# A change to a kernel

A Trainium2 kernel in Tile. Each change is traced through the code before it is run; then its result is given, and at the end why.

## The inputs

From the reference program:

~~~python
D_MODEL = 1024
BATCH = 1
SEQ = 1024
DEPTH = 2
N_EVEN = (DEPTH + 1) // 2
N_ODD = DEPTH // 2
ALPHA = (2 * DEPTH) ** 0.25
BETA = (8 * DEPTH) ** -0.25
LN_EPS = 1e-5
SC_WIDTH = D_MODEL
SC_KERNEL = 3
SSM_INNER = D_MODEL
SSM_HEADDIM = 64
SSM_HEADS = SSM_INNER // SSM_HEADDIM
SSM_GROUPS = 2
SSM_STATE = 128
SSM_CONV = 4
SSM_CHUNK = 128
SSM_XBC = SSM_INNER + 2 * SSM_GROUPS * SSM_STATE
MIX0_IN = 3 * SC_WIDTH + SSM_INNER + SSM_XBC + SSM_HEADS
MIX0_OUT = SC_WIDTH + SSM_INNER
FOX_HEADS = 16
FOX_HEADDIM = D_MODEL // FOX_HEADS
FOX_WIDTH = FOX_HEADS * FOX_HEADDIM
FOX_IN = 3 * FOX_WIDTH + FOX_HEADS
FOX_BLOCK = 128
D_FF = 2816
FFN_KERNEL = 3
kernel_name = 'hybrid_sconv_ssd_fox_deepnorm'
~~~

The reference program's inputs, by name, type and shape:

~~~text
x: float32 [1, 1024, 1024]
sc_ssm_w_in: float32 [1, 1024, 5648]
sc_conv_w: float32 [1, 3, 1024]
ssm_conv_w: float32 [1, 4, 1536]
ssm_conv_b: float32 [1, 1536]
ssm_dt_bias: float32 [1, 16]
ssm_a_log: float32 [1, 16]
ssm_d: float32 [1, 16]
ssm_norm_g: float32 [1, 1024]
sc_ssm_w_out: float32 [1, 2048, 1024]
fox_w_in: float32 [1, 1024, 3088]
fox_b_f: float32 [1, 16]
fox_w_out: float32 [1, 1024, 1024]
ffn_w_up: float32 [2, 1024, 5632]
ffn_conv_w: float32 [2, 3, 5632]
ffn_conv_b: float32 [2, 5632]
ffn_w_down: float32 [2, 2816, 1024]
ln_mix_g: float32 [2, 1024]
ln_mix_b: float32 [2, 1024]
ln_ffn_g: float32 [2, 1024]
ln_ffn_b: float32 [2, 1024]
~~~

## The kernel

This version passes the check below.

~~~python
import math
from contextlib import ExitStack
import concourse.bass as bass
import concourse.tile as tile
from concourse import mybir
from concourse._compat import with_exitstack
from concourse.masks import make_identity
F32 = mybir.dt.float32
F32R = mybir.dt.float32r
AF = mybir.ActivationFunctionType
ALU = mybir.AluOpType
PSUM = bass.MemoryType.PSUM
DRAM = bass.MemoryType.DRAM
P = 128
L = 1024
D = 1024
NT = L // P
KD = D // P
NH = 16
DFF = 2816
NFF = DFF // P
ALPHA = 4.0 ** 0.25
EPS = 1e-5
GF = 2
GO = 2
MASKED = 1e38
LAG = 1
FILL = 44
class Net:
    def __init__(self, ctx, tc, io):
        self.ctx, self.tc, self.nc, self.io = ctx, tc, tc.nc, io
        pool = lambda name, **k: ctx.enter_context(tc.tile_pool(name=name, **k))
        self.const = pool("const", bufs=1)
        self.xp = pool("xT", bufs=1)
        self.wp = pool("w", bufs=1)
        self.ps = pool("ps", bufs=1, space=PSUM)
        self.mm_next = 0
        self.low_engine = self.nc.vector
        self.dr = pool("dr", bufs=1, space=DRAM)
        self.small = pool("small", bufs=4)
        self.consts()
    def mm_ps(self, among=(0, 1, 2)):
        n = among[self.mm_next % len(among)]
        self.mm_next += len(among) > 1
        return self.ps.tile([P, L], F32, tag=f"mm{n}", name="mm")
    def sm_ps(self):
        return self.ps.tile([P, 512], F32, tag="sm", name="sm", bufs=2)
    def consts(self):
        nc, c, io = self.nc, self.const, self.io
        self.ident = c.tile([P, P], F32, name="ident")
        make_identity(nc, self.ident)
        self.tri = c.tile([P, P], F32, name="tri")
        nc.gpsimd.memset(self.tri, 1.0)
        nc.gpsimd.affine_select(out=self.tri, in_=self.tri, compare_op=ALU.is_ge, fill=0.0,
                                base=0, pattern=[[1, P]], channel_multiplier=-1)
        self.ones = c.tile([P, P], F32, name="ones")
        nc.gpsimd.memset(self.ones, 1.0)
        self.nhalf = c.tile([P, 16], F32, name="nhalf")
        nc.gpsimd.memset(self.nhalf, -0.5)
    def params(self):
        nc, c, io = self.nc, self.const, self.io
        def load(name, shape, src):
            t = c.tile(shape, F32, name=name)
            nc.sync.dma_start(t, src)
            return t
        self.ffn_cw = load("ffn_cw", [P, 2, 44, 3], io["ffn_conv_w"])
        self.ffn_cb = load("ffn_cb", [P, 2, 44], io["ffn_conv_b"])
        self.sc_cw = load("sc_cw", [P, 8, 3], io["sc_conv_w"])
        self.ssm_cw = load("ssm_cw", [P, 12, 4], io["ssm_conv_w"])
        self.ssm_cb = load("ssm_cb", [P, 12], io["ssm_conv_b"])
        self.norm_g = load("norm_g", [P, 8], io["ssm_norm_g"])
        row = lambda a: a.broadcast_to([P, a.shape[-1]])
        self.dt_bias = load("dt_bias", [P, NH], row(io["ssm_dt_bias"]))
        self.a_log = load("a_log", [P, NH], row(io["ssm_a_log"]))
        self.d_skip = load("d_skip", [P, NH], row(io["ssm_d"]))
        self.b_f = load("b_f", [P, NH], row(io["fox_b_f"]))
    def split(self, high, low, src, engine=None):
        self.nc.scalar.copy(high, src)
        (engine or self.nc.vector).tensor_sub(low, src, high.bitcast(F32))
    def weight(self, src, pool=None, bufs=2):
        raw = self.wp.tile([P, D], F32, tag="wraw", name="wraw", bufs=2)
        self.nc.sync.dma_start(raw, src)
        pool = pool or self.wp
        h = pool.tile([P, D], F32R, tag="wh", name="wh", bufs=bufs)
        l = pool.tile([P, D], F32R, tag="wl", name="wl", bufs=bufs)
        self.split(h, l, raw, self.low_engine)
        return h, l
    def new_xT(self):
        self.xh = self.xp.tile([P, KD, L], F32R, tag="xh", name="xh")
        self.xl = self.xp.tile([P, KD, L], F32R, tag="xl", name="xl")
        self.fresh = 3
    def project_steps(self, srcs, among=(0, 1, 2), each=48):
        nc = self.nc
        ws = [src if isinstance(src, tuple) else self.weight(src) for src in srcs]
        ps = [self.mm_ps(among) for _ in srcs]
        steps = [(k, t, n, half) for k in range(KD) for t in range(len(srcs)) for n in range(3) for half in range(2)]
        if len(srcs) == 1 and (self.fresh > 0 or len(among) == 1):
            self.fresh -= 1
            steps.sort(key=lambda s: s[3])
        for i, (k, t, n, half) in enumerate(steps):
            h, l = ws[t]
            w, x = ((h, self.xh), (h, self.xl), (l, self.xh))[n]
            hs = slice(half * 512, half * 512 + 512)
            nc.tensor.matmul(ps[t][:, hs], lhsT=w[:, k * P:(k + 1) * P], rhs=x[:, k, hs],
                             start=(k == 0 and n == 0), stop=(k == KD - 1 and n == 2))
            if i % each == each - 1:
                yield
        return ps
    def project(self, *srcs):
        steps = self.project_steps(srcs)
        while True:
            try:
                next(steps)
            except StopIteration as stop:
                return stop.value if len(srcs) > 1 else stop.value[0]
    def conv(self, out, ps, w, bias=None):
        nc = self.nc
        K = w.shape[-1]
        if bias is None:
            nc.scalar.activation(out, ps, AF.Copy, scale=w[:, K - 1:K])
        else:
            nc.scalar.activation(out, ps, AF.Identity, scale=w[:, K - 1:K], bias=bias)
        for s in range(1, K):
            nc.vector.scalar_tensor_tensor(out=out[:, s:], in0=ps[:, :L - s], scalar=w[:, K - 1 - s:K - s],
                                           in1=out[:, s:], op0=ALU.mult, op1=ALU.add)
    def down(self, ys, ws, evac):
        nc = self.nc
        for i in range(NT):
            ts = slice(i * P, (i + 1) * P)
            ps = self.mm_ps()
            for j, ((yh, yl), (wh, wl)) in enumerate(zip(ys, ws)):
                for n, (y, w) in enumerate(((yh, wh), (yh, wl), (yl, wh))):
                    for half in range(2):
                        hs = slice(half * 512, half * 512 + 512)
                        nc.tensor.matmul(ps[:, hs], lhsT=y[:, ts], rhs=w[:, hs],
                                         start=(j == 0 and n == 0), stop=(j == len(ys) - 1 and n == 2))
            evac(i, ps)
    def log1p_exp_neg_abs(self, x, tmp):
        nc, V = self.nc, self.nc.vector
        e, d, z, p = tmp
        nc.scalar.activation(e, x, AF.Abs)
        nc.scalar.activation(e, e, AF.Exp, scale=-1.0)
        V.tensor_scalar_add(d, e, 2.0)
        V.reciprocal(d, d)
        V.tensor_mul(d, d, e)
        V.tensor_mul(z, d, d)
        V.tensor_scalar_mul(p, z, 1.0 / 17)
        for c in (15, 13, 11, 9, 7, 5, 3):
            V.scalar_tensor_tensor(out=p, in0=p, scalar=1.0 / c, in1=z, op0=ALU.add, op1=ALU.mult)
        V.scalar_tensor_tensor(out=p, in0=p, scalar=1.0, in1=d, op0=ALU.add, op1=ALU.mult)
        return p
    def inv_sqrt(self, out, var, n):
        v = self.small.tile([P, n], F32, tag="isq", name="isq")
        self.nc.vector.tensor_scalar_add(v, var, EPS)
        self.nc.gpsimd.tensor_tensor(out, v, self.nhalf[:, :n], op=ALU.pow)
    def thin_weight(self, src):
        nc = self.nc
        raw = self.wp.tile([P, KD, P], F32, tag="wraw", name="wraw", bufs=2)
        nc.gpsimd.memset(raw, 0.0)
        nc.sync.dma_start(raw[:, :, :NH], src)
        h = self.wp.tile([P, D], F32R, tag="wh", name="wh", bufs=2)
        l = self.wp.tile([P, D], F32R, tag="wl", name="wl", bufs=2)
        self.split(h, l, raw.rearrange("p k c -> p (k c)"))
        return h, l
    def token_major_16(self, ps, t):
        nc = self.nc
        nc.scalar.copy(t[:NH], ps[:NH])
        tp = self.sm_ps()
        for i in range(NT):
            nc.tensor.transpose(tp[:, i * NH:(i + 1) * NH], t[:NH, i * P:(i + 1) * P], self.ident[:NH, :NH])
        return tp
    def ln_params(self, pool, g, b):
        lg = pool.tile([P, D], F32, name="lng")
        lb = pool.tile([P, D], F32, name="lnb")
        self.nc.sync.dma_start(lg, g.broadcast_to([P, D]))
        self.nc.sync.dma_start(lb, b.broadcast_to([P, D]))
        return lg, lb
    def layer_norm(self, r, rsum, lg, lb, junk):
        nc, V = self.nc, self.nc.vector
        t = lambda name: self.small.tile([P, 1], F32, tag=name, name=name)
        nm, sq, rs = t("nm"), t("sq"), t("rs")
        V.tensor_scalar_mul(nm, rsum, -1.0 / D)
        nc.scalar.activation(junk, r, AF.Square, bias=nm, accum_out=sq)
        V.scalar_tensor_tensor(out=r, in0=r, scalar=nm, in1=lg, op0=ALU.add, op1=ALU.mult)
        V.tensor_scalar(sq, sq, 1.0 / D, EPS, op0=ALU.mult, op1=ALU.add)
        nc.gpsimd.tensor_tensor(rs, sq, self.nhalf[:, :1], op=ALU.pow)
        V.scalar_tensor_tensor(out=r, in0=r, scalar=rs, in1=lb, op0=ALU.mult, op1=ALU.add)
    def to_xT(self, i, r):
        nc = self.nc
        ts = slice(i * P, (i + 1) * P)
        for q in range(2):
            ps = self.sm_ps()
            for k in range(4):
                nc.tensor.transpose(ps[:, k * P:(k + 1) * P], r[:, (4 * q + k) * P:(4 * q + k + 1) * P], self.ident)
            ks = slice(4 * q, 4 * q + 4)
            self.split(self.xh[:, ks, ts], self.xl[:, ks, ts], ps.rearrange("p (k t) -> p k t", k=4))
    def ffn(self, layer, r, last):
        nc, tc, io = self.nc, self.tc, self.io
        xh, xl = self.xh, self.xl
        with tc.tile_pool(name=f"ffn{layer}", bufs=1) as fp:
            lg, lb = self.ln_params(fp, io["ln_ffn_g"][layer], io["ln_ffn_b"][layer])
            junk = fp.tile([P, D], F32, tag="ug", name="junk", bufs=4)
            rsum = self.small.tile([P, NT], F32, tag="rsum", name="rsum", bufs=1)
            def up(j):
                t = []
                for c in (j, NFF + j):
                    ps = self.project(io["ffn_w_up"][layer, c])
                    a = fp.tile([P, L], F32, tag="ug", name="ug", bufs=4)
                    self.conv(a, ps, self.ffn_cw[:, layer, c], self.ffn_cb[:, layer, c:c + 1])
                    t.append(a)
                u, g = t
                nc.scalar.activation(g, g, AF.Silu)
                nc.vector.tensor_mul(u, u, g)
                h = fp.tile([P, L], F32R, tag="hh", name="hh", bufs=GF + 2)
                l = fp.tile([P, L], F32R, tag="hl", name="hl", bufs=GF + 2)
                self.split(h, l, u)
                return h, l
            ys = []
            for g in range(0, NFF, GF):
                first, final = g == 0, g + GF == NFF
                while len(ys) < (NFF if g + 2 * GF >= NFF else g + GF + 1):
                    ys.append(up(len(ys)))
                ws = [self.weight(io["ffn_w_down"][layer, j], fp, GF + 1) for j in range(g, g + GF)]
                if final and not last:
                    self.new_xT()
                def evac(i, ps):
                    nc.vector.scalar_tensor_tensor(out=r[i], in0=r[i], scalar=ALPHA if first else 1.0, in1=ps,
                                                   op0=ALU.mult, op1=ALU.add,
                                                   **({"accum_out": rsum[:, i:i + 1]} if final else {}))
                    if final:
                        self.layer_norm(r[i], rsum[:, i:i + 1], lg, lb, junk)
                        if last:
                            nc.sync.dma_start(io["out"][i * P:(i + 1) * P, :], r[i])
                        else:
                            self.to_xT(i, r[i])
                self.down(ys[g:g + GF], ws, evac)
    def mixer0(self):
        nc, tc, io = self.nc, self.tc, self.io
        V = nc.vector
        win = io["sc_ssm_w_in"]
        self.new_xT()
        self.fresh = 0
        first = []
        for k in range(KD):
            if k < 2:
                first.append(self.weight(win[32 + k]))
            raw = self.rp.tile([P, L], F32, tag=f"r{k}", name="xraw")
            nc.sync.dma_start(raw, io["xT"][k])
            self.split(self.xh[:, k, :], self.xl[:, k, :], raw)
        ya_d = self.dr.tile([8, P, L], F32, name="ya_d")
        acs_d = self.dr.tile([P, P], F32, name="acs_d")
        u_d = self.dr.tile([8, P, L], F32, name="u_d")
        with ExitStack() as s1:
            cq = s1.enter_context(tc.tile_pool(name="cq", bufs=1))
            xs = [self.rp.tile([P, D], F32, tag=f"r{c}", name=f"xs{c}") for c in range(NT)]
            with ExitStack() as s2:
                sp = s2.enter_context(tc.tile_pool(name="ssd", bufs=1))
                started = self.project(*first)
                self.params()
                sm = lambda name: sp.tile([P, P], F32, name=name)
                chead = lambda a: a.rearrange("p (c h) -> p c h", h=NH)
                over_c = lambda a: a.unsqueeze(1).broadcast_to([P, NT, NH])
                dps = self.token_major_16(self.project(self.thin_weight(io["sc_ssm_w_dt"])), cq.tile([P, L], F32, tag="cv", name="t16", bufs=2))
                dtr, dt, dta = sm("dtr"), sm("dt"), sm("dta")
                V.tensor_add(chead(dtr), chead(dps[:, :P]), over_c(self.dt_bias))
                lp = self.log1p_exp_neg_abs(dtr, [sm(n) for n in ("e", "d", "z", "p")])
                V.tensor_scalar_max(dtr, dtr, 0.0)
                V.scalar_tensor_tensor(out=dt, in0=lp, scalar=2.0, in1=dtr, op0=ALU.mult, op1=ALU.add)
                ea = self.small.tile([P, NH], F32, tag="ea", name="ea", bufs=1)
                nc.scalar.activation(ea, self.a_log, AF.Exp)
                V.scalar_tensor_tensor(out=chead(dta), in0=chead(dt), scalar=-1.0, in1=over_c(ea),
                                       op0=ALU.mult, op1=ALU.mult)
                aps = self.sm_ps()
                nc.tensor.matmul(aps[:, :P], lhsT=self.tri, rhs=dta, start=True, stop=True)
                acs, eacs, cd, dtd = sm("acs"), sm("eacs"), sm("cd"), sm("dtd")
                V.tensor_copy(acs, aps[:, :P])
                nc.scalar.activation(eacs, aps[:, :P], AF.Exp)
                tps = self.sm_ps()
                nc.tensor.matmul(tps[:, :P], lhsT=self.ones, rhs=dta, start=True, stop=True)
                nc.scalar.activation(cd, tps[:, :P], AF.Exp)
                V.tensor_sub(dtd, tps[:, :P], acs)
                nc.scalar.activation(dtd, dtd, AF.Exp)
                V.tensor_mul(dtd, dtd, dt)
                rps = self.sm_ps()
                nc.tensor.transpose(rps[:, :P], acs, self.ident)
                acsT = sm("acsT")
                V.tensor_copy(acsT, rps[:, :P])
                nc.sync.dma_start(acs_d, acsT)
                bch, cch, btok = [], [], []
                for j in range(12):
                    ps = started[j] if j < 2 else self.project(win[32 + j])
                    if j < 8:
                        a = cq.tile([P, L], F32, tag="cv", name="cv", bufs=2)
                    else:
                        a = sp.tile([P, L], F32, name=f"bc{j}")
                        (bch if j < 10 else cch).append(a)
                    self.conv(a, ps, self.ssm_cw[:, j], self.ssm_cb[:, j:j + 1])
                    nc.scalar.activation(a, a, AF.Silu)
                    if j >= 10:
                        continue
                    if j >= 8:
                        b = sp.tile([P, L], F32, name=f"btok{j - 8}")
                        btok.append(b)
                    for q in range(2):
                        tp = self.sm_ps()
                        for c in range(4):
                            nc.tensor.transpose(tp[:, c * P:(c + 1) * P], a[:, (4 * q + c) * P:(4 * q + c + 1) * P], self.ident)
                        if j >= 8:
                            nc.scalar.copy(b[:, q * 512:q * 512 + 512], tp)
                        else:
                            for c in range(4):
                                nc.scalar.copy(xs[4 * q + c][:, j * P:(j + 1) * P], tp[:, c * P:(c + 1) * P])
                state = [None, None]
                def ssd(c, g):
                    cs = slice(c * P, (c + 1) * P)
                    gs = slice(g * 512, g * 512 + 512)
                    hs = slice(c * NH + g * 8, c * NH + g * 8 + 8)
                    heads = lambda a: a.rearrange("p (h d) -> p h d", h=8)
                    per_head = lambda a, n: a[:, hs].unsqueeze(2).broadcast_to([P, 8, n])
                    xc = xs[c][:, gs]
                    R = sp.tile([P, L], F32, tag="R", name="R", bufs=3)
                    nc.sync.dma_start(R, acs_d[hs, :].rearrange("h t -> (h t)").unsqueeze(0).broadcast_to([P, L]))
                    for h in range(8):
                        V.tensor_scalar(R[:, h * P:(h + 1) * P], R[:, h * P:(h + 1) * P],
                                        acs[:, hs.start + h:hs.start + h + 1], 0.0, op0=ALU.subtract, op1=ALU.min)
                    nc.scalar.activation(R, R, AF.Exp)
                    cps = self.sm_ps()
                    nc.tensor.matmul(cps[:, :P], lhsT=bch[g][:, cs], rhs=cch[g][:, cs], start=True, stop=True)
                    cb = sp.tile([P, P], F32, tag="cb", name="cb", bufs=2)
                    V.tensor_mul(cb, cps[:, :P], self.tri)
                    V.tensor_mul(heads(R), heads(R), cb.unsqueeze(1).broadcast_to([P, 8, P]))
                    xdt = sp.tile([P, 512], F32, tag="xdt", name="xdt", bufs=2)
                    V.tensor_mul(heads(xdt), heads(xc), per_head(dt, 64))
                    yps = self.sm_ps()
                    for h in range(8):
                        nc.tensor.matmul(yps[:, h * 64:(h + 1) * 64], lhsT=R[:, h * P:(h + 1) * P],
                                         rhs=xdt[:, h * 64:(h + 1) * 64], start=True, stop=True)
                    if c < NT - 1:
                        xdd = sp.tile([P, 512], F32, tag="xdd", name="xdd", bufs=2)
                        V.tensor_mul(heads(xdd), heads(xc), per_head(dtd, 64))
                        sps = self.sm_ps()
                        nc.tensor.matmul(sps, lhsT=btok[g][:, cs], rhs=xdd, start=True, stop=True)
                    V.tensor_mul(heads(xc), heads(xc), self.d_skip[:, g * 8:g * 8 + 8].unsqueeze(2).broadcast_to([P, 8, 64]))
                    V.tensor_add(xc, xc, yps)
                    if c > 0:
                        ops = self.sm_ps()
                        nc.tensor.matmul(ops, lhsT=cch[g][:, cs], rhs=state[g], start=True, stop=True)
                        yo = sp.tile([P, 512], F32, tag="yo", name="yo", bufs=2)
                        V.tensor_mul(heads(yo), heads(ops), per_head(eacs, 64))
                        V.tensor_add(xc, xc, yo)
                    if c < NT - 1:
                        S = sp.tile([P, 512], F32, tag=f"S{g}", name=f"S{g}", bufs=2)
                        if c == 0:
                            V.tensor_copy(S, sps)
                        else:
                            V.tensor_mul(heads(S), heads(state[g]), per_head(cd, 64))
                            V.tensor_add(S, S, sps)
                        state[g] = S
                for j in range(8):
                    ps = self.project(win[8 + j])
                    cc = cq.tile([P, L], F32, tag="cv", name="cv", bufs=2)
                    nc.scalar.copy(cc, ps)
                    ps = self.project(win[16 + j])
                    V.tensor_mul(cc, cc, ps)
                    q = cq.tile([P, L], F32, tag="q", name="q", bufs=2)
                    self.conv(q, cc, self.sc_cw[:, j])
                    ps = self.project(win[j])
                    V.tensor_mul(q, q, ps)
                    nc.sync.dma_start(ya_d[j], q)
                    for g in range(2):
                        ssd(j, g)
            qps = self.sm_ps()
            for j in range(8):
                ps = self.project(win[24 + j])
                u = cq.tile([P, L], F32, tag="cv", name="u", bufs=2)
                nc.scalar.activation(u, ps, AF.Silu)
                for q in range(2):
                    tp = self.sm_ps()
                    hs = slice(q * 512, q * 512 + 512)
                    for c in range(4):
                        nc.tensor.transpose(tp[:, c * P:(c + 1) * P], xs[4 * q + c][:, j * P:(j + 1) * P], self.ident)
                    V.tensor_mul(u[:, hs], u[:, hs], tp)
                nc.sync.dma_start(u_d[j], u)
                sq = cq.tile([P, L], F32, tag="q", name="sq", bufs=2)
                nc.scalar.activation(sq, u, AF.Square)
                for i in range(NT):
                    nc.tensor.matmul(qps[:, j * 8 + i:j * 8 + i + 1], lhsT=sq[:, i * P:(i + 1) * P],
                                     rhs=self.ones[:, 0:1], start=True, stop=True)
            ms = self.small.tile([P, 16], F32, tag="ms", name="ms", bufs=1)
            V.tensor_reduce(out=ms.rearrange("p (g i) -> p g i", g=2),
                            in_=qps[:, :64].rearrange("p (g j i) -> p g i j", g=2, j=4),
                            axis=mybir.AxisListType.X, op=ALU.add)
            V.tensor_scalar_mul(ms, ms, 1.0 / 512)
            rstd = self.const.tile([P, 16], F32, name="rstd")
            self.inv_sqrt(rstd, ms, 16)
            r = [self.rp.tile([P, D], F32, tag=f"r{i}", name=f"r{i}") for i in range(NT)]
            for i in range(NT):
                nc.sync.dma_start(r[i], io["x"][i * P:(i + 1) * P, :])
            op = s1.enter_context(tc.tile_pool(name="op", bufs=1))
            lg, lb = self.ln_params(op, io["ln_mix_g"][0], io["ln_mix_b"][0])
            junk = cq.tile([P, D], F32, tag="q", name="junk", bufs=2)
            rsum = self.small.tile([P, NT], F32, tag="rsum", name="rsum", bufs=1)
            for g0 in range(0, 16, GO):
                ys, ws = [], []
                for j in range(g0, g0 + GO):
                    h = op.tile([P, L], F32R, tag="yh", name="yh", bufs=GO + 1)
                    l = op.tile([P, L], F32R, tag="yl", name="yl", bufs=GO + 1)
                    raw = op.tile([P, L], F32, tag="yr", name="yr", bufs=2)
                    nc.sync.dma_start(raw, ya_d[j] if j < 8 else u_d[j - 8])
                    if j < 8:
                        self.split(h, l, raw)
                    else:
                        gcol = self.norm_g[:, j - 8:j - 7]
                        nc.scalar.activation(h, raw, AF.Copy, scale=gcol)
                        V.scalar_tensor_tensor(out=l, in0=raw, scalar=gcol, in1=h.bitcast(F32),
                                               op0=ALU.mult, op1=ALU.subtract)
                    ys.append((h, l))
                    ws.append(self.weight(io["sc_ssm_w_out"][j], op, GO + 1))
                if g0 + GO == 16:
                    self.new_xT()
                def evac(i, ps):
                    if g0 == 0:
                        V.scalar_tensor_tensor(out=r[i], in0=r[i], scalar=ALPHA, in1=ps, op0=ALU.mult, op1=ALU.add)
                    elif g0 < 8:
                        V.tensor_add(r[i], r[i], ps)
                    else:
                        k = (g0 - 8) // 4 * 8 + i
                        V.scalar_tensor_tensor(out=r[i], in0=ps, scalar=rstd[:, k:k + 1], in1=r[i],
                                               op0=ALU.mult, op1=ALU.add,
                                               **({"accum_out": rsum[:, i:i + 1]} if g0 + GO == 16 else {}))
                    if g0 + GO == 16:
                        self.layer_norm(r[i], rsum[:, i:i + 1], lg, lb, junk)
                        self.to_xT(i, r[i])
                self.down(ys, ws, evac)
        return r
    def attention(self, r_in):
        nc, tc, io = self.nc, self.tc, self.io
        V = nc.vector
        win = io["fox_w_in"]
        x_d = self.x_d = self.dr.tile([L, D], F32, name="x_d")
        o_d = self.o_d = self.dr.tile([8, P, L], F32, name="o_d")
        cum_d = self.dr.tile([NH, NT, P], F32, name="cum_d")
        for i in range(NT):
            nc.sync.dma_start(x_d[i * P:(i + 1) * P, :], r_in[i])
        with tc.tile_pool(name="fox", bufs=1) as fp:
            scratch = [t[:, n * P:(n + 1) * P] for t in
                       [self.rp.tile([P, L], F32, tag=f"r{k}", name="scratch") for k in (6, 7)] for n in range(5)]
            tmp = scratch.pop
            mask = tmp()
            nc.gpsimd.memset(mask, 0.0)
            nc.gpsimd.affine_select(out=mask, in_=mask, compare_op=ALU.is_ge, fill=MASKED,
                                    base=0, pattern=[[-1, P]], channel_multiplier=1)
            maskr = fp.tile([P, P], F32R, name="maskr")
            V.tensor_copy(maskr, mask)
            identr = fp.tile([P, P], F32R, name="identr")
            V.tensor_copy(identr, self.ident)
            fps = self.token_major_16(self.project(self.thin_weight(io["fox_w_f"])), self.rp.tile([P, L], F32, tag="r5", name="t16"))
            fl = tmp()
            chead = lambda a: a.rearrange("p (c h) -> p c h", h=NH)
            V.tensor_add(chead(fl), chead(fps[:, :P]), self.b_f.unsqueeze(1).broadcast_to([P, NT, NH]))
            lp = self.log1p_exp_neg_abs(fl, [tmp() for _ in range(4)])
            V.tensor_scalar_min(fl, fl, 0.0)
            lf = tmp()
            V.scalar_tensor_tensor(out=lf, in0=lp, scalar=-2.0, in1=fl, op0=ALU.mult, op1=ALU.add)
            cps = self.sm_ps()
            for i in range(NT):
                for j in range(i + 1):
                    nc.tensor.matmul(cps[:, i * NH:(i + 1) * NH], lhsT=self.tri if j == i else self.ones,
                                     rhs=lf[:, j * NH:(j + 1) * NH], start=(j == 0), stop=(j == i))
            cum = tmp()
            V.tensor_copy(cum, cps[:, :P])
            tps = self.sm_ps()
            nc.tensor.transpose(tps[:, :P], cum, self.ident)
            cumT = tmp()
            V.tensor_copy(cumT, tps[:, :P])
            for i in range(NT):
                nc.sync.dma_start(cum_d[:, i, :], cumT[i * NH:(i + 1) * NH, :])
            half = [slice(0, 512), slice(512, L)]
            sides = [(slice(0, 64), slice(64, P)), (slice(64, P), slice(0, 64))]
            heads = {}
            def qkv(pr):
                pv, = yield from self.project_steps((win[16 + pr],), (0,), 4)
                vc = fp.tile([P, L], F32, tag="vc", name="vc", bufs=1)
                v = fp.tile([P, NT, 2, P], F32R, tag="v", name="v", bufs=2)
                for h in half:
                    nc.scalar.copy(vc[:, h], pv[:, h])
                yield
                tp = self.mm_ps((0,))
                for c in range(NT):
                    nc.tensor.transpose(tp[:, c * P:(c + 1) * P], vc[:, c * P:(c + 1) * P], self.ident)
                tv = tp.rearrange("p (c e d) -> p c e d", c=NT, e=2)
                for e in range(2):
                    self.split(v[:, :, e, 0:64], v[:, :, e, 64:128], tv[:, :, e, :])
                yield
                pk, = yield from self.project_steps((win[8 + pr],), (0,), 4)
                kl = fp.tile([P, L], F32R, tag="kl", name="kl", bufs=2)
                kh = [fp.tile([P, L], F32R, tag="kh", name="kh", bufs=3) for _ in range(2)]
                for h in half:
                    for e, (a, b) in enumerate(sides):
                        self.split(kh[e][a, h], kl[a, h], pk[a, h])
                        nc.scalar.copy(kh[e][b, h], pk[a, h])
                yield
                pq, = yield from self.project_steps((win[pr],), (0,), 4)
                q = [fp.tile([P, L], F32R, tag="q", name="q", bufs=3) for _ in range(2)]
                for h in half:
                    for e, (a, b) in enumerate(sides):
                        nc.scalar.activation(q[e][a, h], pq[a, h], AF.Copy, scale=-0.125)
                        V.scalar_tensor_tensor(out=q[e][b, h], in0=pq[a, h], scalar=-0.125, in1=q[e][a, h].bitcast(F32),
                                               op0=ALU.mult, op1=ALU.subtract)
                heads[pr] = q, kh, kl, v
            ring = {}
            def rotating(name, slots):
                n = ring[name] = ring.get(name, -1) + 1
                pool, tag = slots[n % len(slots)]
                return pool.tile([P, L], F32, tag=tag, name=name)
            bias, probs, out = {}, {}, {}
            def scores(pr, e, i):
                q, kh, kl, _ = heads[pr]
                n = (i + 1) * P
                ts = slice(i * P, n)
                es = slice(e * 64, e * 64 + 64)
                if i == 0:
                    cb = bias[pr, e] = rotating("cb", [(self.rp, "r7"), (fp, "cb1")])
                    nc.sync.dma_start(cb, cum_d[2 * pr + e].rearrange("c t -> (c t)").unsqueeze(0).broadcast_to([P, L]))
                cb = bias[pr, e]
                sps = self.mm_ps((1, 2))
                for m, (a, k) in enumerate(((q[e], kh[e]), (q[e][es], kl[es]))):
                    for b in range(0, n, 512):
                        bs = slice(b, min(b + 512, n))
                        nc.tensor.matmul(sps[:, bs], lhsT=a[:, ts], rhs=k[:, bs], start=(m == 0),
                                         stop=(m == 1 and bs.stop < n))
                nc.tensor.matmul(sps[:, ts], lhsT=identr, rhs=maskr, start=False, stop=True)
                s = probs[pr, e, i] = rotating("s", [(self.rp, "r4"), (self.rp, "r5"), (fp, "s2")])
                mn = self.small.tile([P, 1], F32, tag="mn", name="mn")
                V.tensor_tensor_reduce(out=s[:, :n], in0=sps[:, :n], in1=cb[:, :n], op0=ALU.add,
                                       op1=ALU.min, scale=1.0, scalar=3e38, accum_out=mn)
                sm = self.small.tile([P, 1], F32, tag="sum", name="sum")
                nc.scalar.activation(s[:, :n], s[:, :n], AF.Exp, scale=-1.0, bias=mn, accum_out=sm)
                V.reciprocal(sm, sm)
                V.tensor_scalar_mul(s[:, :n], s[:, :n], sm)
            def weigh(pr, e, i):
                g = i // 2
                if i % 2 == 0:
                    out[pr, e, g] = [self.rp.tile([P, 4, 256], F32R, tag=f"r{n}", name="p") if g % 2 == 0 else
                                     fp.tile([P, 4, 256], F32R, tag="p", name="p", bufs=4)
                                     for n in range(2 * (g // 2 + 1))]
                pt, s = out[pr, e, g], probs.pop((pr, e, i))
                for b in range(0, i + 1, 4):
                    m = min(4, i + 1 - b)
                    tp = self.sm_ps()
                    for c in range(m):
                        nc.tensor.transpose(tp[:, c * P:(c + 1) * P], s[:, (b + c) * P:(b + c + 1) * P], self.ident)
                    tv = tp[:, :m * P].rearrange("p (c t) -> p c t", c=m)
                    cs = slice(i % 2 * P, i % 2 * P + P)
                    self.split(pt[b // 2][:, :m, cs], pt[b // 2 + 1][:, :m, cs], tv)
            def values(pr, e, g):
                v = heads[pr][3]
                pt = out.pop((pr, e, g))
                if (e, g) == (0, 0):
                    out[pr] = self.rp.tile([P, L], F32, tag="r6", name="o")
                o = out[pr]
                ops = self.sm_ps()
                for j in range(2 * g + 2):
                    cs = slice(P if j == 2 * g + 1 else 0, 256)
                    for m in range(2):
                        nc.tensor.matmul(ops[:, cs], lhsT=v[:, j, e, :], rhs=pt[j // 4 * 2 + m][:, j % 4, cs],
                                         start=(j == 0 and m == 0), stop=(j == 2 * g + 1 and m == 1))
                ot = fp.tile([64, 256], F32, tag="ot", name="ot", bufs=2)
                nc.scalar.copy(ot, ops[64:128, :256])
                V.tensor_add(o[e * 64:e * 64 + 64, g * 256:g * 256 + 256], ops[0:64, :256], ot)
                if (e, g) == (1, 3):
                    nc.sync.dma_start(o_d[pr], out.pop(pr))
            for _ in qkv(0):
                pass
            items = [(pr, e, i) for pr in range(8) for e in range(2) for i in range(NT)]
            filler, done, owed = None, 0, 0.0
            for n in range(len(items) + LAG + 1):
                if n < len(items):
                    pr, e, i = items[n]
                    if (e, i) == (0, 0):
                        for _ in filler or ():
                            pass
                        filler = qkv(pr + 1) if pr < 7 else iter(())
                    scores(*items[n])
                    owed += FILL * (i + 1) / 72
                    while owed >= 1:
                        next(filler, None)
                        owed -= 1
                if 0 <= n - LAG < len(items):
                    weigh(*items[n - LAG])
                if n > LAG and items[n - LAG - 1][2] % 2:
                    pr, e, i = items[n - LAG - 1]
                    values(pr, e, i // 2)
    def mixer1_out(self):
        nc, tc, io = self.nc, self.tc, self.io
        V = nc.vector
        x_d, o_d = self.x_d, self.o_d
        r = [self.rp.tile([P, D], F32, tag=f"r{i}", name=f"r{i}") for i in range(NT)]
        for i in range(NT):
            nc.sync.dma_start(r[i], x_d[i * P:(i + 1) * P, :])
        with tc.tile_pool(name="op2", bufs=1) as op:
            lg, lb = self.ln_params(op, io["ln_mix_g"][1], io["ln_mix_b"][1])
            junk = op.tile([P, D], F32, name="junk")
            rsum = self.small.tile([P, NT], F32, tag="rsum", name="rsum", bufs=1)
            for g0 in range(0, 8, GO):
                ys, ws = [], []
                for j in range(g0, g0 + GO):
                    h = op.tile([P, L], F32R, tag="yh", name="yh", bufs=GO + 1)
                    l = op.tile([P, L], F32R, tag="yl", name="yl", bufs=GO + 1)
                    raw = op.tile([P, L], F32, tag="yr", name="yr", bufs=2)
                    nc.sync.dma_start(raw, o_d[j])
                    self.split(h, l, raw)
                    ys.append((h, l))
                    ws.append(self.weight(io["fox_w_out"][j], op, GO + 1))
                if g0 + GO == 8:
                    self.new_xT()
                def evac(i, ps):
                    V.scalar_tensor_tensor(out=r[i], in0=r[i], scalar=ALPHA if g0 == 0 else 1.0, in1=ps,
                                           op0=ALU.mult, op1=ALU.add,
                                           **({"accum_out": rsum[:, i:i + 1]} if g0 + GO == 8 else {}))
                    if g0 + GO == 8:
                        self.layer_norm(r[i], rsum[:, i:i + 1], lg, lb, junk)
                        self.to_xT(i, r[i])
                self.down(ys, ws, evac)
        return r
    def run(self):
        self.rp = self.ctx.enter_context(self.tc.tile_pool(name="r", bufs=1))
        r = self.mixer0()
        self.ffn(0, r, False)
        self.attention(r)
        r = self.mixer1_out()
        self.ffn(1, r, True)
@with_exitstack
def trunk(ctx, tc, io):
    Net(ctx, tc, io).run()
def _inputs(a):
    import numpy as np
    c = np.ascontiguousarray
    cols = lambda w: c(w.reshape(8, P, -1, P).transpose(2, 1, 0, 3).reshape(-1, P, D))
    rows = lambda w: c(w.reshape(-1, P, w.shape[-1]))
    by_ch = lambda w: c(w.reshape(-1, w.shape[-1] // P, P).transpose(2, 1, 0))
    thin = lambda w: c(w.reshape(8, P, NH).transpose(1, 0, 2))
    x = a["x"][0]
    w0, w1 = a["sc_ssm_w_in"][0], a["fox_w_in"][0]
    return {
        "x": c(x),
        "xT": c(x.T.reshape(8, P, L)),
        "sc_ssm_w_in": cols(w0[:, :5632]),
        "sc_ssm_w_dt": thin(w0[:, 5632:]),
        "sc_conv_w": by_ch(a["sc_conv_w"][0]),
        "ssm_conv_w": by_ch(a["ssm_conv_w"][0]),
        "ssm_conv_b": c(a["ssm_conv_b"][0].reshape(12, P).T),
        "ssm_dt_bias": c(a["ssm_dt_bias"]),
        "ssm_a_log": c(a["ssm_a_log"]),
        "ssm_d": c(a["ssm_d"]),
        "ssm_norm_g": c(a["ssm_norm_g"][0].reshape(8, P).T),
        "sc_ssm_w_out": rows(a["sc_ssm_w_out"][0]),
        "fox_w_in": cols(w1[:, :3072]),
        "fox_w_f": thin(w1[:, 3072:]),
        "fox_b_f": c(a["fox_b_f"]),
        "fox_w_out": rows(a["fox_w_out"][0]),
        "ffn_w_up": c(np.stack([cols(w) for w in a["ffn_w_up"]])),
        "ffn_conv_w": c(np.stack([by_ch(w) for w in a["ffn_conv_w"]], 1)),
        "ffn_conv_b": c(a["ffn_conv_b"].reshape(2, 44, P).transpose(2, 0, 1)),
        "ffn_w_down": c(np.stack([rows(w) for w in a["ffn_w_down"]])),
        "ln_mix_g": c(a["ln_mix_g"][:, None]),
        "ln_mix_b": c(a["ln_mix_b"][:, None]),
        "ln_ffn_g": c(a["ln_ffn_g"][:, None]),
        "ln_ffn_b": c(a["ln_ffn_b"][:, None]),
    }
def build(arrays):
    import concourse.bacc as bacc
    nc = bacc.Bacc("TRN2", target_bir_lowering=False, num_devices=1)
    io = {n: nc.dram_tensor(f"in_{n}", a.shape, mybir.dt.from_np(a.dtype), kind="ExternalInput").ap()
          for n, a in arrays.items()}
    io["out"] = nc.dram_tensor("out", (L, D), F32, kind="ExternalOutput").ap()
    with tile.TileContext(nc) as tc:
        trunk(tc, io)
    return nc
def kernel(**inputs):
    import numpy as np
    from concourse.bass_utils import run_bass_kernel_spmd
    arrays = _inputs({n: np.asarray(a) for n, a in inputs.items()})
    nc = build(arrays)
    r = run_bass_kernel_spmd(nc, [{f"in_{n}": a for n, a in arrays.items()}], core_ids=[0])
    return r.results[0]["out"].reshape(1, L, D)
~~~

## The check

Each version is built for the chip and then run in the instruction-level simulator with its race detector on. The run must end, and the outputs must be finite and agree with the reference within bounds. A version can fail by a data race, a semaphore race, a deadlock, NaN or inf, wrong values, a read of memory that it has not written, or a refusal by the build. The simulator fills memory that was never written with NaN and refuses most reads of bytes that still belong to an earlier tile. Tile gives a tile its slot at its first write; tiles of one tag take their slots in the order in which the code first writes them, while other ready work may be reordered; a deadlock over slots is found when the kernel is built.

## Change 1, to the kernel above

~~~diff
--- before.py
+++ after.py
@@ -25,7 +25,9 @@
 GO = 2
 MASKED = 1e38
 LAG = 1
-FILL = 44
+FILL = 36
+LEAD = -4
+NPROJ = 3
 class Net:
     def __init__(self, ctx, tc, io):
         self.ctx, self.tc, self.nc, self.io = ctx, tc, tc.nc, io
@@ -478,42 +480,76 @@
             half = [slice(0, 512), slice(512, L)]
             sides = [(slice(0, 64), slice(64, P)), (slice(64, P), slice(0, 64))]
             heads = {}
-            def qkv(pr):
-                pv, = yield from self.project_steps((win[16 + pr],), (0,), 4)
-                vc = fp.tile([P, L], F32, tag="vc", name="vc", bufs=1)
-                v = fp.tile([P, NT, 2, P], F32R, tag="v", name="v", bufs=2)
-                for h in half:
-                    nc.scalar.copy(vc[:, h], pv[:, h])
-                yield
-                tp = self.mm_ps((0,))
-                for c in range(NT):
-                    nc.tensor.transpose(tp[:, c * P:(c + 1) * P], vc[:, c * P:(c + 1) * P], self.ident)
-                tv = tp.rearrange("p (c e d) -> p c e d", c=NT, e=2)
-                for e in range(2):
-                    self.split(v[:, :, e, 0:64], v[:, :, e, 64:128], tv[:, :, e, :])
-                yield
-                pk, = yield from self.project_steps((win[8 + pr],), (0,), 4)
-                kl = fp.tile([P, L], F32R, tag="kl", name="kl", bufs=2)
-                kh = [fp.tile([P, L], F32R, tag="kh", name="kh", bufs=3) for _ in range(2)]
-                for h in half:
-                    for e, (a, b) in enumerate(sides):
-                        self.split(kh[e][a, h], kl[a, h], pk[a, h])
-                        nc.scalar.copy(kh[e][b, h], pk[a, h])
-                yield
-                pq, = yield from self.project_steps((win[pr],), (0,), 4)
-                q = [fp.tile([P, L], F32R, tag="q", name="q", bufs=3) for _ in range(2)]
-                for h in half:
-                    for e, (a, b) in enumerate(sides):
-                        nc.scalar.activation(q[e][a, h], pq[a, h], AF.Copy, scale=-0.125)
-                        V.scalar_tensor_tensor(out=q[e][b, h], in0=pq[a, h], scalar=-0.125, in1=q[e][a, h].bitcast(F32),
+            tiles, singles = {}, [t[:, h] for t in [self.mm_ps((n,)) for n in range(3)] for h in half]
+            places, banks = singles[:NPROJ], singles[NPROJ:]
+            def evacuations(pr, kind, n, ps):
+                h = half[n]
+                if n == 0:
+                    if kind == "v":
+                        tiles["vc"] = fp.tile([P, L], F32, tag="vc", name="vc", bufs=1)
+                        tiles["v"] = fp.tile([P, NT, 2, P], F32R, tag="v", name="v", bufs=2)
+                    elif kind == "k":
+                        tiles["kl"] = fp.tile([P, L], F32R, tag="kl", name="kl", bufs=2)
+                        tiles["kh"] = [fp.tile([P, L], F32R, tag="kh", name="kh", bufs=3) for _ in range(2)]
+                    else:
+                        tiles["q"] = [fp.tile([P, L], F32R, tag="q", name="q", bufs=3) for _ in range(2)]
+                if kind == "v":
+                    vc, v = tiles["vc"], tiles["v"]
+                    nc.scalar.copy(vc[:, h], ps)
+                    yield
+                    for c in range(4):
+                        nc.tensor.transpose(ps[:, c * P:(c + 1) * P], vc[:, (4 * n + c) * P:(4 * n + c + 1) * P], self.ident)
+                    tv = ps.rearrange("p (c e d) -> p c e d", c=4, e=2)
+                    for e in range(2):
+                        yield
+                        self.split(v[:, 4 * n:4 * n + 4, e, 0:64], v[:, 4 * n:4 * n + 4, e, 64:128], tv[:, :, e, :])
+                    return
+                for e, (a, b) in enumerate(sides):
+                    if kind == "k":
+                        kh, kl = tiles["kh"][e], tiles["kl"]
+                        self.split(kh[a, h], kl[a, h], ps[a])
+                        nc.scalar.copy(kh[b, h], ps[a])
+                    else:
+                        q = tiles["q"][e]
+                        nc.scalar.activation(q[a, h], ps[a], AF.Copy, scale=-0.125)
+                        V.scalar_tensor_tensor(out=q[b, h], in0=ps[a], scalar=-0.125, in1=q[a, h].bitcast(F32),
                                                op0=ALU.mult, op1=ALU.subtract)
-                heads[pr] = q, kh, kl, v
+                    if e == 0:
+                        yield
+                if kind == "q" and n == 1:
+                    heads[pr] = tiles["q"], tiles["kh"], tiles["kl"], tiles["v"]
+            def projections():
+                work = [(pr, kind, base + pr) for pr in range(8) for kind, base in (("v", 16), ("k", 8), ("q", 0))]
+                ready, pending = self.weight(win[work[0][2]]), iter(())
+                for u, (pr, kind, _) in enumerate(work):
+                    w, ready = ready, None
+                    for n in range(2):
+                        place = places.pop(0)
+                        for m in range(KD * 3):
+                            k, t = divmod(m, 3)
+                            a, x = ((w[0], self.xh), (w[0], self.xl), (w[1], self.xh))[t]
+                            nc.tensor.matmul(place, lhsT=a[:, k * P:(k + 1) * P], rhs=x[:, k, half[n]],
+                                             start=(m == 0), stop=(m == KD * 3 - 1))
+                            if m % 4 == 3:
+                                next(pending, None)
+                                yield
+                            if m == 12 and n == 0 and u + 1 < len(work):
+                                ready = self.weight(win[work[u + 1][2]])
+                        for _ in pending:
+                            pass
+                        places.append(place)
+                        pending = evacuations(pr, kind, n, place)
+                for _ in pending:
+                    yield
             ring = {}
             def rotating(name, slots):
                 n = ring[name] = ring.get(name, -1) + 1
                 pool, tag = slots[n % len(slots)]
                 return pool.tile([P, L], F32, tag=tag, name=name)
-            bias, probs, out = {}, {}, {}
+            def next_bank():
+                banks.append(banks.pop(0))
+                return banks[-1]
+            bias, probs, scale, out = {}, {}, {}, {}
             def scores(pr, e, i):
                 q, kh, kl, _ = heads[pr]
                 n = (i + 1) * P
@@ -523,21 +559,22 @@
                     cb = bias[pr, e] = rotating("cb", [(self.rp, "r7"), (fp, "cb1")])
                     nc.sync.dma_start(cb, cum_d[2 * pr + e].rearrange("c t -> (c t)").unsqueeze(0).broadcast_to([P, L]))
                 cb = bias[pr, e]
-                sps = self.mm_ps((1, 2))
+                parts = [(slice(b, min(b + 512, n)), next_bank()) for b in range(0, n, 512)]
                 for m, (a, k) in enumerate(((q[e], kh[e]), (q[e][es], kl[es]))):
-                    for b in range(0, n, 512):
-                        bs = slice(b, min(b + 512, n))
-                        nc.tensor.matmul(sps[:, bs], lhsT=a[:, ts], rhs=k[:, bs], start=(m == 0),
+                    for bs, ps in parts:
+                        nc.tensor.matmul(ps[:, :bs.stop - bs.start], lhsT=a[:, ts], rhs=k[:, bs], start=(m == 0),
                                          stop=(m == 1 and bs.stop < n))
-                nc.tensor.matmul(sps[:, ts], lhsT=identr, rhs=maskr, start=False, stop=True)
+                w = ts.start % 512
+                nc.tensor.matmul(parts[-1][1][:, w:w + P], lhsT=identr, rhs=maskr, start=False, stop=True)
                 s = probs[pr, e, i] = rotating("s", [(self.rp, "r4"), (self.rp, "r5"), (fp, "s2")])
                 mn = self.small.tile([P, 1], F32, tag="mn", name="mn")
-                V.tensor_tensor_reduce(out=s[:, :n], in0=sps[:, :n], in1=cb[:, :n], op0=ALU.add,
-                                       op1=ALU.min, scale=1.0, scalar=3e38, accum_out=mn)
-                sm = self.small.tile([P, 1], F32, tag="sum", name="sum")
+                for bs, ps in parts:
+                    V.tensor_tensor_reduce(out=s[:, bs], in0=ps[:, :bs.stop - bs.start], in1=cb[:, bs], op0=ALU.add,
+                                           op1=ALU.min, scale=1.0, scalar=mn if bs.start else 3e38, accum_out=mn)
+                sm = self.small.tile([P, 1], F32, tag="sum", name="sum", bufs=8)
                 nc.scalar.activation(s[:, :n], s[:, :n], AF.Exp, scale=-1.0, bias=mn, accum_out=sm)
                 V.reciprocal(sm, sm)
-                V.tensor_scalar_mul(s[:, :n], s[:, :n], sm)
+                scale[pr, e, i] = sm
             def weigh(pr, e, i):
                 g = i // 2
                 if i % 2 == 0:
@@ -565,22 +602,22 @@
                     for m in range(2):
                         nc.tensor.matmul(ops[:, cs], lhsT=v[:, j, e, :], rhs=pt[j // 4 * 2 + m][:, j % 4, cs],
                                          start=(j == 0 and m == 0), stop=(j == 2 * g + 1 and m == 1))
+                for i in range(2):
+                    sm = scale.pop((pr, e, 2 * g + i))
+                    nc.tensor.transpose(ops[:, 256 + i * P:256 + (i + 1) * P], sm.broadcast_to([P, P]), self.ident)
                 ot = fp.tile([64, 256], F32, tag="ot", name="ot", bufs=2)
                 nc.scalar.copy(ot, ops[64:128, :256])
-                V.tensor_add(o[e * 64:e * 64 + 64, g * 256:g * 256 + 256], ops[0:64, :256], ot)
+                V.tensor_add(ot, ops[0:64, :256], ot)
+                V.tensor_mul(o[e * 64:e * 64 + 64, g * 256:g * 256 + 256], ops[0:64, 256:], ot)
                 if (e, g) == (1, 3):
                     nc.sync.dma_start(o_d[pr], out.pop(pr))
-            for _ in qkv(0):
-                pass
             items = [(pr, e, i) for pr in range(8) for e in range(2) for i in range(NT)]
-            filler, done, owed = None, 0, 0.0
+            filler, owed = projections(), LEAD
             for n in range(len(items) + LAG + 1):
                 if n < len(items):
                     pr, e, i = items[n]
-                    if (e, i) == (0, 0):
-                        for _ in filler or ():
-                            pass
-                        filler = qkv(pr + 1) if pr < 7 else iter(())
+                    while pr not in heads:
+                        next(filler, None)
                     scores(*items[n])
                     owed += FILL * (i + 1) / 72
                     while owed >= 1:
~~~

### Trace

1. The hunks in order.
   - Constants: `FILL` 44 to 36, new `LEAD = -4`, `NPROJ = 3`.
   - `qkv` becomes `evacuations` and `projections`. It uses six half-tiles of tags mm0, mm1, mm2 (one bank each), and tags vc, v, kl, kh, q, wh, wl.
   - `next_bank` rotates the banks that `scores` uses.
   - `scores`: per-bank `parts`, a chained `mn`, tag "sum" with 8 buffers, and no normalisation of `s`.
   - `values`: transposes of `sm` into columns 256 to 511 of `ops`, then an add and a multiply.
   - Driver: one filler for all pairs, with `while pr not in heads`.

2. PSUM split. `singles` holds mm0 low, mm0 high, mm1 low, mm1 high, mm2 low, mm2 high. Each half is 512 fp32 = 2 KiB, so one bank. `places` takes the first three and `banks` the last three. Could another mm tile be requested while these are live? `self.project(self.thin_weight(...))` comes before the `singles` line, and inside attention nothing later calls `mm_ps`. `mixer1_out` requests mm tiles after every access here is written. mm1 is shared by a place and a score bank, but the banks differ, so one group's start flag does not clear the other's bits.

3. Place reuse. Half 0 uses place A, half 1 B, half 2 C, half 3 A. `pending` for half 0 is advanced during half 1, and `for _ in pending: pass` empties it before half 2. So A's reads, including the transposes back into A for kind v, are written in code before half 3's `start=(m == 0)`. Tile then tracks WAR and WAW on that bank. Each half has 24 matmuls and six advances. Kind v needs four and k and q need two, so all fit.

4. Shared `tiles`. Could v of pair pr+1 overwrite `tiles["v"]` before `heads[pr]` is set? evac(q,1) of pair pr runs in the first two calls of v half 0 of pr+1. evac(v,0) of pr+1 starts in half 1, six calls later. The order holds. At `n == 1` the tiles made at `n == 0` are reused, and both halves are written before `heads[pr]` exists. The last pair: the closing `for _ in pending: yield` runs e=0, then e=1 and the `heads[7]` assignment, so the `while` terminates.

5. Pacing and slots. One pair is 6 halves of 6 calls = 36. `heads[pr]` appears at global call 36(pr+1)+2. Pair 0 starts at 38. `owed` goes from -4 to 32, reaching 70, and the `while` adds 4 to reach 74 = 36*2+2. Later pairs gain 0.5*(i+1) per item, 18 per head, exact in binary: 74, 110, and so on.

6. kh has 3 slots. New `kh` tiles for pr+1 are first written at calls +19 and +20 of that pair's block, i.e. 17 and 18 calls after pair pr starts. Is `kh[0]` of pair pr already finished in code when the second is written? Before item (pr,0,7) 14 calls were made; `scores(pr,0,7)` is written, then calls 15 to 18. The last reader of `kh[0]` therefore precedes the new `kh[1]`. The first new tile takes the slot of the previous pair's `kh[1]`, whose last reader is `scores(pr-1,1,7)`. Pair 0 lags four more calls, which is later and safer. No cycle arises.

7. q has 3 slots: new tiles come at calls +31 and +32, i.e. 29 and 30 after the start, inside e=1, when `q[0]` of pr is finished. kl has 2: new at 17 calls, and pr-1 is finished. v has 2: its first write is the split at call +9, 7 calls after the start, reached at item i=4 (7.5 owed). `values(pr-1,1,3)` is written at item (pr,0,1), so that slot's last reader comes earlier. vc has 1: its readers end in evac(v,1) of the same pair. wh/wl have 2: the next weight is loaded at m == 12 of half 0, with weight u-1's matmuls all written. Slots close for every tag.

8. `scores` parts. i=0: one part 0:128, w=0. i=3: one part 0:512, w=384. i=4: parts 0:512 and 512:640, w=0. i=7: second part 512:1024, w = 896 % 512 = 384. The mask matmul lands on the diagonal block in `parts[-1]` after both products, with start=False and its bits set by m=0. Two parts out of three rotating banks never coincide. `stop` is given at m=1 on the first part and by the mask on the last.

9. Chained minimum. The first call seeds 3e38 and writes `mn`. The second takes `mn` as its [P, 1] scalar and writes `mn`. Is the read ordered after the first write? Both are Vector instructions on one tile, and the Trainium skill's VectorE page warns that the DRAIN alone does not make such a read safe. Tile's RAW tracking on `mn` supplies the wait. Inside one instruction the seed is needed before the final accumulator value is written. Each call has one PSUM tensor input. Whether the builder takes an AP as this seed is not printed. Pointer scalars are a normal Vector operand form.

10. Deferred scale. Probabilities are now exp(min - s), at most 1, and the high/low split keeps relative accuracy. `sm` of an even item lives until `values` three iterations later, so about four are live against 8 slots. `weigh` reads `s` after Exp, with three rotating slots as before. Both `scale` keys 2g and 2g+1 exist when `values` pops them.

11. Transposes in `values`. `sm.broadcast_to([P, P])` is [128,128] with step 0, so its transpose gives every partition row sm[token]. Could the start flag of a transpose damage the accumulation in columns 0:256? The PSUM page of the Trainium skill says clearing removes bits and not data, and the group has stopped by then. TensorE pairs in one bank keep queue order under Tile, so the transposes stay behind the last value matmul. Columns 256:384 belong to token tile 2g and 384:512 to 2g+1, matching the output columns. Token order is right.

12. Final arithmetic. `ot` copies ops[64:128], becomes ops[0:64] + ot, and is multiplied by ops[0:64, 256:], all written. Each Vector instruction has one PSUM and one SBUF tensor input, both starting at partition 0. ScalarE's copy and the Vector reads share a bank within one tensor, which Tile serialises. Growth of "sum" is four [P,1] tiles, negligible.

13. Weighing. No fault was found on any path. The riskiest places are the second `kh` slot, closed by `scores(*items[n])` standing before the `while owed >= 1` loop at item (pr,0,7), and the AP seed of `tensor_tensor_reduce`, closed for ordering by Tile's RAW tracking on `mn` but resting on builder acceptance. The forecast is a pass, with the remaining doubt on that operand and on the step-0 transpose operand.

Verdict before the run: it passes the check (chance of passing: 84 in 100).

### Result

The version passed the check.

## Why change 1 passed

A near version deadlocked:

~~~text
DeadlockException: Deadlock detected!
Tile mm_9593 (needed by I-9632, InstMatmult from kernel.py::528) is waiting for a slot of tag 'mm0' of pool 'ps' (bufs=1); all of that tag's slots are held by mm_9592.
Tile wh_9689 (needed by I-9691, InstTensorCopy from kernel.py::79) is waiting for a slot of tag 'wh' (without tag= or offset=, a tile's tag is its name) of pool 'w' (bufs=2); all of that tag's slots are held by wh_9598, wh_9617.
Tile wraw_9860 (needed by I-9861, InstDMACopy from kernel.py::83) is waiting for a slot of tag 'wraw' (without tag= or offset=, a tile's tag is its name) of pool 'w' (bufs=2); all of that tag's slots are held by wraw_9687, wraw_9758.
[cut]
~~~

From that version to this one (the hunks that bear on the fault; 4 others are left out):

~~~diff
--- before.py
+++ after.py
@@ -480,7 +481,8 @@
             sides = [(slice(0, 64), slice(64, P)), (slice(64, P), slice(0, 64))]
             heads = {}
-            tiles, places = {}, [self.mm_ps((0,))[:, h] for h in half]
-            def evacuations(pr, kind, n):
-                h, ps = half[n], places[n]
+            tiles, singles = {}, [t[:, h] for t in [self.mm_ps((n,)) for n in range(3)] for h in half]
+            places, banks = singles[:NPROJ], singles[NPROJ:]
+            def evacuations(pr, kind, n, ps):
+                h = half[n]
                 if n == 0:
                     if kind == "v":
@@ -523,8 +525,9 @@
                     w, ready = ready, None
                     for n in range(2):
+                        place = places.pop(0)
                         for m in range(KD * 3):
                             k, t = divmod(m, 3)
                             a, x = ((w[0], self.xh), (w[0], self.xl), (w[1], self.xh))[t]
-                            nc.tensor.matmul(places[n], lhsT=a[:, k * P:(k + 1) * P], rhs=x[:, k, half[n]],
+                            nc.tensor.matmul(place, lhsT=a[:, k * P:(k + 1) * P], rhs=x[:, k, half[n]],
                                              start=(m == 0), stop=(m == KD * 3 - 1))
                             if m % 4 == 3:
@@ -543,9 +547,8 @@
                 pool, tag = slots[n % len(slots)]
                 return pool.tile([P, L], F32, tag=tag, name=name)
-            banks = [t[:, h] for t in [self.mm_ps((n,)) for n in (1, 2)] for h in half]
             def next_bank():
                 banks.append(banks.pop(0))
                 return banks[-1]
-            bias, probs, out = {}, {}, {}
+            bias, probs, scale, out = {}, {}, {}, {}
             def scores(pr, e, i):
                 q, kh, kl, _ = heads[pr]
~~~

The easiest break was holding two projection places as two separate tiles of tag `mm0`, which has one slot (`bufs=1` in pool `ps`). The passing version builds `singles` with `[t[:, h] for t in [self.mm_ps((n,)) for n in range(3)] for h in half]`: each tag's tile is requested once and then cut into two 512-column halves. Both halves belong to one tile, so a write to the second half needs no new slot.

The near version wrote `[self.mm_ps((0,))[:, h] for h in half]`, which calls `mm_ps` once per half and gives two tiles of `mm0`. `places[0]` and `places[1]` were then used in turn for every projection. The first matmul into `places[1]` needs the slot, but the holder is not released until its last access, and later projections still write `places[0]` behind that matmul. This is the message: `mm_9593` waits for `mm0`, held by `mm_9592`. The `wh` and `wraw` waits are likely consequences, since weights stay held while matmuls are stuck.

The near version's `banks` already used the inner-list form. The original kernel took one `mm0` tile per projection, and one more for the transposes of v, and wrote each one's last reads before requesting the next. The deciding rule comes from the task's slot statement and the message. Operand legality and `kh` timing also held in the run; a changed `LEAD` or `NPROJ` alone was not run.

The trace in hindsight. The forecast was right. Step 2 decided it: it lists `mm0 low, mm0 high` as halves and finds no further `mm_ps` request while they are live. It does not spell out that requesting a tile inside the loop over halves would deadlock, and step 13 ranks `kh` and the accumulator seed above it. Steps 3 to 8 and 10 recount correctly: six advances per half, `heads[pr]` at call 36(pr+1)+2, 14 calls before item 7, four live `sm` tiles. Steps 9 and 13 left builder acceptance of `mn` as a seed and of the step-0 transpose operand open; the pass settles both for the builder and simulator, not for a chip.

To carry over. When a change keeps slices of a tile alive across a whole loop, count the `tile()` calls per tag in the comprehension: one call sliced twice fits `bufs=1`, while one call per slice deadlocks if both are reused and a later use of the first depends on work behind the second's first write.
